# A change to a kernel

A Trainium2 kernel in Tile. Each change is traced through the code before it is run; then its result is given, and at the end why.

## The inputs

From the reference program:

~~~python
D_MODEL = 1024
BATCH = 1
SEQ = 1024
DEPTH = 2
GRID_W = 64
CTX_LEN = 256
HEAD_DIM = 64
ATTN_SCALE = HEAD_DIM ** -0.5
CONV_A_CH = D_MODEL // 2
CONV_A_WIDTH = 31
CONV_B_CH = D_MODEL // 2
CONV_B_WIDTH = 3
CONV_SPLITS = [CONV_A_CH, 2 * CONV_A_CH, 2 * CONV_A_CH + CONV_B_CH, 2 * CONV_A_CH + 2 * CONV_B_CH]
CONV_IN_COLS = 2 * CONV_A_CH + 3 * CONV_B_CH
CONV_OUT_ROWS = CONV_A_CH + CONV_B_CH
GQA_Q_HEADS = (D_MODEL // 2) // HEAD_DIM
GQA_KV_HEADS = GQA_Q_HEADS // 4
NA_HEADS = (D_MODEL // 2) // HEAD_DIM
NA_WIN_ROWS = 8
NA_WIN_COLS = 16
Q_BLOCK = 128
ROPE_THETA = 10000.0
ROPE_AXIS_DIM = HEAD_DIM // 2
Q_COLS_C = GQA_Q_HEADS * HEAD_DIM
KV_COLS_C = GQA_KV_HEADS * HEAD_DIM
COLS_D = NA_HEADS * HEAD_DIM
ATTN_SPLITS = [Q_COLS_C, Q_COLS_C + KV_COLS_C, Q_COLS_C + 2 * KV_COLS_C,
               Q_COLS_C + 2 * KV_COLS_C + COLS_D, Q_COLS_C + 2 * KV_COLS_C + 2 * COLS_D]
ATTN_IN_COLS = Q_COLS_C + 2 * KV_COLS_C + 3 * COLS_D
N_GROUPS = 4
~~~

The reference program's inputs, by name, type and shape:

~~~text
x: float32 [1, 1024, 1024]
c: float32 [1, 1024]
ctx: float32 [1, 256, 1024]
c_ctx: float32 [1024]
ada_w: float32 [2, 1024, 6144]
ada_b: float32 [2, 6144]
ln1_g: float32 [2, 1024]
ln1_b: float32 [2, 1024]
ln2_g: float32 [2, 1024]
ln2_b: float32 [2, 1024]
conv_w_in: float32 [1, 1024, 2560]
conv_w_out: float32 [1, 1024, 1024]
conv_a_dw_w: float32 [1, 31, 512]
conv_a_dw_b: float32 [1, 512]
conv_a_ln_g: float32 [1, 512]
conv_a_ln_b: float32 [1, 512]
conv_b_dw_w: float32 [1, 3, 512]
attn_w_in: float32 [1, 1024, 2304]
attn_w_out: float32 [1, 1024, 1024]
q_norm_g: float32 [1, 64]
k_norm_g: float32 [1, 64]
na_rel_bias: float32 [1, 8, 15, 31]
router_w1: float32 [2, 1024, 4]
router_b1: float32 [2, 4]
router_w2: float32 [2, 1024, 32]
router_b2: float32 [2, 32]
expert_w_gate: float32 [2, 32, 1024, 512]
expert_w_up: float32 [2, 32, 1024, 512]
expert_w_down: float32 [2, 32, 512, 1024]
~~~

## The kernel

This version passes the check below. Parts that the changes do not touch are left out, as marked.

~~~python
from contextlib import ExitStack
import numpy as np
import concourse.bass as bass
import concourse.tile as tile
from concourse import mybir
F32 = mybir.dt.float32
F32R = mybir.dt.float32r
BF = mybir.dt.bfloat16
I32 = mybir.dt.int32
AF = mybir.ActivationFunctionType
OP = mybir.AluOpType
AX = mybir.AxisListType
ET = mybir.EngineType
PS = bass.MemoryType.PSUM
DR = bass.MemoryType.DRAM
D = 1024
NL, NC = 1024, 256
NT = NL + NC
E = 32
ALPHA = 4.0 ** 0.25
LN_EPS = 1e-5
RMS_EPS = 1e-6
SCALE = 64 ** -0.5
NEG = -1e30
class Ctx:
    def __init__(self, nc, tc):
        self.nc, self.tc, self.bufs, self.sfx = nc, tc, {}, ""
    def buf(self, name, shape, dt, n=2, ps=False):
        if self.sfx and name in ("sel", "gf", "gi_i", "xg", "xT"):
            name, n = name + self.sfx, {"xT": 2, "gf": 2}.get(name, 1)
        if name not in self.bufs:
            pool = self.mps if ps else self.mp
            self.bufs[name] = [0, [pool.tile(list(shape), dt, name=f"{name}{i}") for i in range(n)]]
        b = self.bufs[name]
        b[0] += 1
        return b[1][b[0] % len(b[1])]
    def piece(self):
        t = self.ring[self.ring_i % len(self.ring)]
        self.ring_i += 1
        return t
NFIRST = 2
HEAVY, LIGHT = 7, 3
def step_of_rank():
    steps = list(range(NFIRST))
    rest = list(range(NFIRST, E))
    heavy, light = rest[:HEAVY], rest[HEAVY:]
    order = []
    for h in heavy:
        order += light[:LIGHT] + [h]
        light = light[LIGHT:]
    order = steps + order + light
    inv = [0] * E
    for i, r in enumerate(order):
        inv[r] = i
    return inv
def consts(K):
    nc, p = K.nc, K.cp
    K.iota_f = p.tile([128, 128], F32, name="iota_f")
    nc.gpsimd.iota(K.iota_f, pattern=[[1, 128]], base=0, channel_multiplier=0, allow_small_or_imprecise_dtypes=True)
    jp = p.tile([128, 128], F32, name="jp")
    nc.gpsimd.iota(jp, pattern=[[1, 128]], base=0, channel_multiplier=-1, allow_small_or_imprecise_dtypes=True)
    K.ident = p.tile([128, 128], F32, name="ident")
    nc.vector.tensor_scalar(K.ident, jp, 0.0, None, op0=OP.is_equal)
    K.before = p.tile([128, 128], BF, name="before")
    nc.vector.tensor_scalar(K.before, jp, 0.0, None, op0=OP.is_gt)
    K.ones_b = p.tile([128, 128], BF, name="ones_b")
    nc.vector.memset(K.ones_b, 1.0)
    K.onesf = p.tile([128, 64], F32, name="onesf")
    nc.vector.memset(K.onesf, 1.0)
    K.mean5 = p.tile([128, 128], F32, name="mean5")
    nc.vector.memset(K.mean5, 1.0 / 512.0)
    K.eps = p.tile([128, 2], F32, name="eps")
    nc.vector.memset(K.eps[:, 0:1], LN_EPS)
    nc.vector.memset(K.eps[:, 1:2], RMS_EPS)
    K.pcol = p.tile([128, 1], F32, name="pcol")
    nc.gpsimd.iota(K.pcol, pattern=[[1, 1]], base=0, channel_multiplier=1, allow_small_or_imprecise_dtypes=True)
    K.qcol = p.tile([128, 1], F32, name="qcol")
    K.hcol = p.tile([128, 1], F32, name="hcol")
    for q in range(4):
        nc.vector.memset(K.qcol[32 * q:32 * q + 32], float(q))
        nc.vector.memset(K.hcol[32 * q:32 * q + 32], float(q // 2))
    K.rep = {}
    for r in (2, 4):
        v = p.tile([128, r, 128 // r], BF, name=f"rep{r}")
        for q in range(r):
            nc.vector.tensor_scalar(v[:, q], jp[:, 0:128 // r], 0.0, None, op0=OP.is_equal)
        K.rep[r] = v.rearrange("p r n -> p (r n)")
    K.thr = p.tile([128, 9], F32, name="thr")
    nc.gpsimd.iota(K.thr, pattern=[[128, 9]], base=128, channel_multiplier=0, allow_small_or_imprecise_dtypes=True)
    K.R = p.tile([128, 10, E, 4], BF, name="R")
    nc.vector.memset(K.R, 1.0)
    nc.vector.tensor_copy(K.R[:, :, :, 0], K.pcol[:, :, None].to_broadcast([128, 10, E]))
    for t in range(10):
        nc.vector.memset(K.R[:, t, :, 1], float(t))
    K.dcol = p.tile([128, 1], F32, name="dcol")
    K.order = p.tile([128, E], F32, name="order")
    for r, i in enumerate(step_of_rank()):
        nc.vector.memset(K.order[:, r:r + 1], float(i))
    K.bonus = p.tile([128, E], F32, name="bonus")
    nc.vector.tensor_scalar(K.bonus, K.iota_f[:, 0:E], -1.0, float(E - 1), op0=OP.mult, op1=OP.add)
    for e in range(NFIRST):
        nc.vector.memset(K.bonus[:, e:e + 1], 1e6 * (NFIRST - e))
    K.posm = p.tile([128, 10, E], F32, name="posm")
    K.gates = p.tile([128, 10, 2], F32, name="gates")
    K.meta = p.tile([1, 4 * E], I32, name="meta")
    K.fcnt = p.tile([128, E], F32, name="fcnt")
def ada(K, l, third):
    nc, a = K.nc, K.a
    with K.tc.tile_pool(name="ada", bufs=1) as p, K.tc.tile_pool(name="adaps", bufs=1, space=PS) as pp:
        ab = p.tile([128, 512], F32, name="ab")
        for j in range(4):
            c0 = third * 2048 + j * 512
            nc.scalar.dma_start(ab[32 * j:32 * j + 32], a["adab"][l:l + 1, c0:c0 + 512].partition_broadcast(32))
        ps = pp.tile([128, 512], F32, name="adp")
        for i in range(4):
            w = K.piece()
            nc.sync.dma_start(w, a["adaw"][l, third, i])
            wv = w.rearrange("p (k n) -> p k n", k=2)
            for kk in range(2):
                k = 2 * i + kk
                for j in range(4):
                    nc.tensor.matmul(ps[32 * j:32 * j + 32], K.sT[:, k], wv[:, kk, 512 * j:512 * j + 512],
                                     start=(k == 0), stop=(k == 7))
        s = p.tile([128, 512], F32, name="ads")
        nc.vector.tensor_tensor(s, ps, ab, op=OP.add)
        if third == 0:
            pt = pp.tile([128, 4, 128], F32, name="adt")
            for i in range(4):
                nc.tensor.transpose(pt[:, i], s[:, 128 * i:128 * i + 128], K.ident)
            K.cols[l] = K.cp.tile([128, 4, 4, 2], F32, name=f"cols{l}")
            nc.vector.tensor_copy(K.cols[l], pt.rearrange("p i (j r) -> p i j r", j=4)[:, :, :, 0:2])
            nc.vector.tensor_scalar(K.cols[l][:, :, 2:4], K.cols[l][:, :, 2:4], 1.0, None, op0=OP.add)
        else:
            for m in range(2):
                for j in range(4):
                    c0 = third * 2048 + j * 512
                    nc.gpsimd.dma_start(K.adad[l, m:m + 1, c0:c0 + 512], s[32 * j + m:32 * j + m + 1])
def col(K, l, m, what, k):
    j, i = divmod(k, 4)
    return K.cols[l][:, i, 2 * what + j, m:m + 1]
def row_bc(K, pool, l, m, what, name):
    t = pool.tile([128, D], F32, name=name)
    K.nc.gpsimd.dma_start(t, K.adad[l, m:m + 1, what * D:what * D + D].partition_broadcast(128))
    return t
def ln_core(K, p, u, n):
    nc = K.nc
    st = p.tile([128, 2, 6], F32, name="ln_st")
    for i in range(2):
        nc.vector.bn_stats(st[:, i], u[:, 512 * i:512 * i + 512])
    mv = p.tile([128, 2], F32, name="ln_mv")
    nc.vector.bn_aggr(mv, st)
    r = p.tile([128, 2], F32, name="ln_r")
    nc.scalar.activation(r[:, 0:1], mv[:, 1:2], AF.Sqrt, bias=K.eps[:, 0:1])
    nc.vector.reciprocal(r[:, 0:1], r[:, 0:1])
    nc.vector.scalar_tensor_tensor(r[:, 1:2], mv[:, 0:1], -1.0, r[:, 0:1], op0=OP.mult, op1=OP.mult)
    nc.scalar.activation(n, u, AF.Identity, bias=r[:, 1:2], scale=r[:, 0:1])
class Post:
    def __init__(K_self, K, l, p, pp):
        s = K_self
        nc, a = K.nc, K.a
        s.K, s.l, s.p, s.pp = K, l, p, pp
        s.lg = p.tile([128, 10, 36], F32, name="lg", bufs=1)
        s.rw = p.tile([128, 8, 64], F32, name="rw", bufs=1)
        nc.scalar.dma_start(s.rw, a["rw"][l])
        s.rb = p.tile([128, 36], F32, name="rb", bufs=1)
        nc.scalar.dma_start(s.rb, a["rb"][l])
        s.g = p.tile([128, D], F32, name="ln1g", bufs=1)
        nc.scalar.dma_start(s.g, a["lnp"][l, 0:1].partition_broadcast(128))
        s.b = p.tile([128, D], F32, name="ln1b", bufs=1)
        nc.scalar.dma_start(s.b, a["lnp"][l, 1:2].partition_broadcast(128))
        s.m = None
    def cond(s, m):
        if s.m == m:
            return
        K, p, nc = s.K, s.p, s.K.nc
        s.m = m
        s.g1 = row_bc(K, p, s.l, m, 2, "g1")
        s.sh2 = row_bc(K, p, s.l, m, 3, "sh2")
        s.sc2 = row_bc(K, p, s.l, m, 4, "sc2")
        nc.vector.tensor_scalar(s.sc2, s.sc2, 1.0, None, op0=OP.add)
    def tile(s, t, y, x):
        K, p, pp, nc = s.K, s.p, s.pp, s.K.nc
        v = nc.vector
        u = p.tile([128, D], F32, name="u")
        for o in range(2):
            v.tensor_tensor(u[:, 512 * o:512 * o + 512], y[o], s.g1[:, 512 * o:512 * o + 512], op=OP.mult)
        v.scalar_tensor_tensor(u, x, ALPHA, u, op0=OP.mult, op1=OP.add)
        n = p.tile([128, D], F32, name="n")
        ln_core(K, p, u, n)
        v.tensor_tensor(n, n, s.g, op=OP.mult)
        v.tensor_tensor(n, n, s.b, op=OP.add)
        nc.scalar.dma_start(K.x1d[128 * t:128 * t + 128], n)
        h = p.tile([128, D], F32, name="h2")
        v.tensor_tensor(h, n, s.sc2, op=OP.mult)
        v.tensor_tensor(h, h, s.sh2, op=OP.add)
        nc.scalar.dma_start(K.h2d[128 * t:128 * t + 128], h)
        hT = p.tile([128, 8, 128], F32, name="h2T")
        for i in range(2):
            pt = pp.tile([128, 4, 128], F32, name="ptp")
            for k in range(4):
                c = 128 * (4 * i + k)
                nc.tensor.transpose(pt[:, k], h[:, c:c + 128], K.ident)
            nc.scalar.activation(hT[:, 4 * i:4 * i + 4], pt, AF.Copy)
        pl = pp.tile([128, 128], F32, name="pl")
        for k in range(8):
            nc.tensor.matmul(pl[0:64], s.rw[:, k], hT[:, k], start=(k == 0), stop=(k == 7))
        lt = p.tile([64, 128], F32, name="lt")
        v.tensor_copy(lt, pl[0:64])
        pq = pp.tile([128, 64], F32, name="pq")
        nc.tensor.transpose(pq, lt, K.ident[0:64, 0:64])
        v.tensor_tensor(s.lg[:, t], pq[:, 0:36], s.rb, op=OP.add)
PADA, PADB = 15, 1
LATA, CTXA, WA = 0, NL + 2 * PADA, NL + NC + 2 * PADA
LATB, CTXB, WB = 0, NL + 2 * PADB, NL + NC + 2 * PADB
CH = [(0, 512, 0), (512, 512, 0), (1024, 256, 1)]
def conv_layer(K):
    nc, tc, a = K.nc, K.tc, K.a
    v = nc.vector
    with ExitStack() as st:
        yp = st.enter_context(tc.tile_pool(name="yp", bufs=1))
        yT = yp.tile([128, 8, NT], F32, name="yT")
        with ExitStack() as s1:
            hp = s1.enter_context(tc.tile_pool(name="hp", bufs=1))
            wp = s1.enter_context(tc.tile_pool(name="cw", bufs=2))
            pp = s1.enter_context(tc.tile_pool(name="cps", bufs=1, space=PS))
            hT = hp.tile([128, 8, NT], F32, name="hT")
            for k in range(8):
                x = wp.tile([128, 1340], F32, name="pad", bufs=4)[:, :NT]
                nc.scalar.dma_start(x, a["xT"][:, k])
                for m, (c0, n) in enumerate(((0, NL), (NL, NC))):
                    v.tensor_scalar(hT[:, k, c0:c0 + n], x[:, c0:c0 + n], col(K, 0, m, 1, k), col(K, 0, m, 0, k),
                                    op0=OP.mult, op1=OP.add)
            small = {}
            for nm, n in (("dwa", 124), ("dba", 4), ("lga", 4), ("lba", 4), ("dwb", 12)):
                small[nm] = hp.tile([128, n], F32, name=nm)
                nc.scalar.dma_start(small[nm], a[nm])
            acc = hp.tile([128, 4, WA], F32, name="acc")
            def mm(ps, w, c, c0, n):
                for k in range(8):
                    nc.tensor.matmul(ps[:, :n], w[:, k, 128 * c:128 * c + 128], hT[:, k, c0:c0 + n],
                                     start=(k == 0), stop=(k == 7))
            for g in range(4):
# ... lines 243 to 246 left out
                pad = wp.tile([128, 1340], F32, name="pad", bufs=4)
# ... lines 248 to 250 left out
                for c0, n, m in CH:
                    pv = pp.tile([128, 512], F32, name="pv", bufs=2)
                    pg = pp.tile([128, 512], F32, name="pg", bufs=2)
                    mm(pg, w, 1, c0, n)
                    mm(pv, w, 0, c0, n)
                    sg = wp.tile([128, 512], F32, name="sg")
# ... lines 257 to 260 left out
                if g == 3:
# ... lines 262 to 264 left out
                    for d in range(1, 31):
                        tp = wp.tile([128, WA], F32, name="tap", bufs=1)
# ... lines 267 to 274 left out
            for g in range(4):
# ... lines 276 to 278 left out
                pad = wp.tile([128, 1340], F32, name="pad", bufs=4)
# ... lines 280 to 282 left out
                for c0, n, m in CH:
                    pv = pp.tile([128, 512], F32, name="pv", bufs=2)
                    pg = pp.tile([128, 512], F32, name="pg", bufs=2)
                    mm(pg, w, 1, c0, n)
                    mm(pv, w, 2, c0, n)
                    sg = wp.tile([128, 512], F32, name="sg")
# ... lines 289 to 291 left out
                cb = wp.tile([128, 1340], F32, name="pad", bufs=4)[:, :WB]
# ... lines 293 to 296 left out
                for c0, n, m in CH:
                    pv = pp.tile([128, 512], F32, name="pv", bufs=2)
# ... lines 299 to 301 left out
            for c0, n, m in CH:
                o = c0 if m == 0 else CTXA
                pm = pp.tile([128, 512], F32, name="pm")
                for g in range(4):
                    nc.tensor.matmul(pm[:, :n], K.mean5, acc[:, g, o:o + n], start=(g == 0), stop=(g == 3))
                pw = pp.tile([128, 512], F32, name="pw")
                for g in range(4):
                    v.tensor_tensor(acc[:, g, o:o + n], acc[:, g, o:o + n], pm[:, :n], op=OP.subtract)
                    sq = wp.tile([128, 512], F32, name="sg")
                    nc.scalar.activation(sq[:, :n], acc[:, g, o:o + n], AF.Square)
                    nc.tensor.matmul(pw[:, :n], K.mean5, sq[:, :n], start=(g == 0), stop=(g == 3))
                rs = wp.tile([128, 512], F32, name="rs")
# ... lines 314 to 327 left out
        p = st.enter_context(tc.tile_pool(name="post", bufs=2))
        pp = st.enter_context(tc.tile_pool(name="postps", bufs=1, space=PS))
# ... lines 330 to 332 left out
def mix_out(K, ps, yT, wo, T, xrow, pp, p):
    nc = K.nc
    for t in range(T):
        ps.cond(0 if t < 8 else 1)
        x = p.tile([128, D], F32, name="xres")
# ... lines 338 to 340 left out
        for o in range(2):
            y = pp.tile([128, 512], F32, name=f"py{o}", bufs=2)
# ... lines 343 to 346 left out
        ps.tile(t, ys, x)
def route(K, lg, T, p, pp):
# ... lines 349 to 353 left out
    def tl(shape, name, dt=F32):
        return p.tile(shape, dt, name="r_" + name, bufs=1)
# ... lines 356 to 364 left out
    x1 = tl([128, T, 4], "x1")
    v.tensor_scalar(x1, e1, 1.0, -64.0, op0=OP.is_ge, op1=OP.mult)
    v.tensor_tensor(x1, x1, K.iota_f[:, None, 0:4].to_broadcast([128, T, 4]), op=OP.add)
    gi = tl([128, T], "gi")
    v.tensor_reduce(gi, x1, axis=AX.X, op=OP.min)
    oh = tl([128, T, 4], "oh")
    v.tensor_tensor(oh, x1, gi[:, :, None].to_broadcast([128, T, 4]), op=OP.is_equal)
    pen = tl([128, T, 4], "pen")
    v.tensor_scalar(pen, oh, 1.0, 1e30, op0=OP.subtract, op1=OP.mult)
    lm = tl([128, T, E], "lm")
    g4 = "p t (g j) -> p t g j"
    v.tensor_tensor(lm.rearrange(g4, g=4), l2.rearrange(g4, g=4), oh[:, :, :, None].to_broadcast([128, T, 4, 8]),
                    op=OP.mult)
    v.tensor_tensor(lm.rearrange(g4, g=4), lm.rearrange(g4, g=4), pen[:, :, :, None].to_broadcast([128, T, 4, 8]),
                    op=OP.add)
    M = tl([128, T, E], "M", BF)
    hot, vals = [], []
    for k in range(2):
        mv = tl([128, T], f"mv{k}")
        v.tensor_reduce(mv, lm, axis=AX.X, op=OP.max)
        xi = tl([128, T, E], f"xi{k}")
        v.tensor_tensor(xi, lm, mv[:, :, None].to_broadcast([128, T, E]), op=OP.is_equal)
        v.scalar_tensor_tensor(xi, xi, -64.0, K.iota_f[:, None, 0:E].to_broadcast([128, T, E]), op0=OP.mult, op1=OP.add)
        mi = tl([128, T], f"mi{k}")
        v.tensor_reduce(mi, xi, axis=AX.X, op=OP.min)
        h = tl([128, T, E], f"h{k}")
        v.tensor_tensor(h, xi, mi[:, :, None].to_broadcast([128, T, E]), op=OP.is_equal)
        if k == 0:
            v.scalar_tensor_tensor(lm, h, -3e30, lm, op0=OP.mult, op1=OP.add)
        vals.append(mv)
        hot.append(h)
    v.tensor_tensor(M, hot[0], hot[1], op=OP.add)
    ps0 = pp.tile([128, T, E], F32, name="pl")
    for t in range(T):
        nc.tensor.matmul(ps0[:, 0], K.ones_b, M[:, t], start=(t == 0), stop=(t == T - 1))
    cnt0 = tl([128, E], "cnt0")
    v.tensor_copy(cnt0, ps0[:, 0])
    d = tl([128, T], "d")
    v.tensor_tensor(d, vals[1], vals[0], op=OP.subtract)
    nc.scalar.activation(d, d, AF.Exp)
    key = tl([128, E], "key")
    v.scalar_tensor_tensor(key, cnt0, 32.0, K.bonus, op0=OP.mult, op1=OP.add)
    big = tl([128, E, E], "big")
    v.tensor_tensor(big, key[:, None, :].to_broadcast([128, E, E]), key[:, :, None].to_broadcast([128, E, E]),
                    op=OP.is_gt)
    rank = tl([128, E], "rank")
    v.tensor_reduce(rank, big, axis=AX.X, op=OP.add)
    io = K.iota_f[:, 0:E]
    v.tensor_tensor(big, rank[:, :, None].to_broadcast([128, E, E]), io[:, None, :].to_broadcast([128, E, E]),
                    op=OP.is_equal)
    v.tensor_tensor(big, big, K.order[:, None, :].to_broadcast([128, E, E]), op=OP.mult)
    step = tl([128, E], "step")
    v.tensor_reduce(step, big, axis=AX.X, op=OP.add)
    stepb = step[:, None, :].to_broadcast([128, T, E])
    for k in range(2):
        v.tensor_tensor(hot[k], hot[k], stepb, op=OP.mult)
        mi = tl([128, T], f"mi{k}")
        v.tensor_reduce(mi, hot[k], axis=AX.X, op=OP.add)
        v.tensor_tensor(hot[k], io[:, None, :].to_broadcast([128, T, E]), mi[:, :, None].to_broadcast([128, T, E]),
                        op=OP.is_equal)
    v.tensor_tensor(M, hot[0], hot[1], op=OP.add)
    v.tensor_copy(K.R[:, :T, :, 2], hot[1])
    ps = pp.tile([128, T, E], F32, name="ptp")
    nc.tensor.matmul(ps, K.before, M, start=True, stop=True)
    ps2 = pp.tile([128, T, E], F32, name="pl")
    nc.tensor.matmul(ps2, K.ones_b, M, start=True, stop=True)
    run = tl([128, T + 1, E], "run")
    v.memset(run[:, 0], 0.0)
    for t in range(T):
        v.tensor_tensor(run[:, t + 1], run[:, t], ps2[:, t], op=OP.add)
    cnt = run[:, T]
    v.tensor_tensor(posm, run[:, :T], ps, op=OP.add)
    f9 = tl([128, E, 9], "f9")
    v.tensor_tensor(f9, cnt[:, :, None].to_broadcast([128, E, 9]), K.thr[:, None, :].to_broadcast([128, E, 9]),
                    op=OP.is_gt)
    nf = tl([128, E], "nf")
    v.tensor_reduce(nf, f9, axis=AX.X, op=OP.add)
    v.tensor_scalar(K.fcnt, nf, 128.0, None, op0=OP.mult)
    tail = tl([128, E], "tail")
    v.tensor_tensor(tail, cnt, K.fcnt, op=OP.subtract)
    v.tensor_tensor(posm, posm, K.fcnt[:, None, :].to_broadcast([128, T, E]), op=OP.subtract)
    off = tl([128, T, E], "off")
    v.tensor_scalar(off, M, 1.0, 1e5, op0=OP.subtract, op1=OP.mult)
    v.tensor_tensor(posm, posm, off, op=OP.add)
    mt = tl([128, 4, E], "mt")
    v.tensor_scalar(mt[:, 0], tail, 0.0, None, op0=OP.is_gt)
    v.scalar_tensor_tensor(mt[:, 1], tail, 32.0, mt[:, 0], op0=OP.is_gt, op1=OP.add)
    v.scalar_tensor_tensor(mt[:, 2], tail, 64.0, mt[:, 1], op0=OP.is_gt, op1=OP.add)
    v.tensor_scalar(mt[:, 1], nf, 0.0, 4.0, op0=OP.is_gt, op1=OP.mult)
    v.tensor_tensor(mt[:, 0], mt[:, 1], mt[:, 2], op=OP.max)
    v.tensor_tensor(big, step[:, None, :].to_broadcast([128, E, E]), io[:, :, None].to_broadcast([128, E, E]),
                    op=OP.is_equal)
    v.tensor_tensor(big, big, io[:, None, :].to_broadcast([128, E, E]), op=OP.mult)
    v.tensor_reduce(mt[:, 1], big, axis=AX.X, op=OP.add)
    v.tensor_copy(mt[:, 3], nf)
    v.tensor_copy(K.meta, mt[0:1].rearrange("p a e -> p (a e)"))
    g = tl([128, T], "g")
    v.tensor_scalar(g, d, 1.0, None, op0=OP.add)
    v.reciprocal(g, g)
    v.tensor_tensor(gates[:, :, 0], g, pg, op=OP.mult)
    v.tensor_tensor(g, g, d, op=OP.mult)
    v.tensor_tensor(gates[:, :, 1], g, pg, op=OP.mult)
def sel(K, e, T, b=None, dcol=None):
    v = K.nc.vector
    pos = K.posm[:, :T, e]
    if b is not None or dcol is not None:
        pb = K.buf("pb", [128, 10], F32, 2)
        if dcol is not None:
            v.tensor_scalar(pb[:, :T], pos, dcol, None, op0=OP.add)
        else:
            v.tensor_scalar(pb[:, :T], pos, K.fcnt[:, e:e + 1], -128.0 * b, op0=OP.add, op1=OP.add)
        pos = pb[:, :T]
    s = K.buf("sel", [128, 10, 128], BF, 4)
    v.tensor_tensor(s[:, :T], K.iota_f[:, None, :].to_broadcast([128, T, 128]),
                    pos[:, :, None].to_broadcast([128, T, 128]), op=OP.is_equal)
    return s
def gidx(K, s, e, T):
    ps = K.buf("ps_i", [128, 4], F32, 1, True)
    for t in range(T):
        K.nc.tensor.matmul(ps, s[:, t], K.R[:, t, e, :], start=(t == 0), stop=(t == T - 1))
    return ps
def gather(K, e, T, s):
    nc, v = K.nc, K.nc.vector
    ps = gidx(K, s, e, T)
    g = K.buf("gf", [128, 4], F32, 4)
    v.tensor_copy(g, ps)
    gi = K.buf("gi_i", [128, 1], I32, 3)
    v.scalar_tensor_tensor(gi, g[:, 1:2], 128.0, g[:, 0:1], op0=OP.mult, op1=OP.add)
    xg = K.buf("xg", [128, D], F32, 2)
    nc.gpsimd.indirect_dma_start(out=xg, out_offset=None, in_=K.h2d,
                                 in_offset=bass.IndirectOffsetOnAxis(ap=gi[:, :1], axis=0))
    return xg, g
def scat_idx(K, g, T, rep, qc):
    v = K.nc.vector
    a = K.buf("sa", [128, 3], F32, 2)
    si = K.buf("si", [128, 1], I32, 2)
    v.scalar_tensor_tensor(a[:, 0:1], g[:, 1:2], 128.0, g[:, 0:1], op0=OP.mult, op1=OP.add)
    v.scalar_tensor_tensor(a[:, 1:2], g[:, 2:3], float(128 * T), a[:, 0:1], op0=OP.mult, op1=OP.add)
    v.scalar_tensor_tensor(a[:, 2:3], g[:, 3:4], -8192.0, a[:, 1:2], op0=OP.mult, op1=OP.add)
    if rep == 1:
        v.tensor_scalar(si, a[:, 2:3], 8192.0, None, op0=OP.add)
    else:
        v.tensor_scalar(a[:, 0:1], a[:, 2:3], 8192.0, float(rep), op0=OP.add, op1=OP.mult)
        v.tensor_scalar(si, a[:, 0:1], qc, None, op0=OP.add)
    return si
def transp(K, xg):
    nc = K.nc
    pt = K.buf("pt", [128, 8, 128], F32, 1, True)
    for k in range(8):
        nc.tensor.transpose(pt[:, k], xg[:, 128 * k:128 * k + 128], K.ident)
    xT = K.buf("xT", [128, 8, 128], F32, 2)
    nc.scalar.activation(xT[:, 0:4], pt[:, 0:4], AF.Copy)
    nc.vector.tensor_copy(xT[:, 4:8], pt[:, 4:8])
    return xT
def scatter(K, y, si, T, rep):
    n = 2 * 128 * T
    dst = K.ysk[0:n] if rep == 1 else K.ysk[0:n].rearrange("n (r d) -> (n r) d", r=rep)
    K.nc.gpsimd.indirect_dma_start(out=dst, out_offset=bass.IndirectOffsetOnAxis(ap=si[:, :1], axis=0), in_=y,
                                   in_offset=None, bounds_check=n * rep - 1, oob_is_err=False)
def arm(K, cls, xT, w, g, T, fill=None, late=None):
    nc, v = K.nc, K.nc.vector
    if cls:
        nc.scalar.preload_act_table(AF.Silu)
    rep = {0: 0, 1: 4, 2: 2, 3: 1}[cls]
    if cls == 3:
        G = K.buf("psG", [128, 512], F32, 1, True)
        U = K.buf("psU", [128, 512], F32, 1, True)
        for o, out in enumerate((G, U)):
            for k in range(8):
                nc.tensor.matmul(out, xT[:, k], w[k // 4][:, k % 4, 512 * o:512 * o + 512], start=(k == 0), stop=(k == 7))
        W = 512
    elif cls:
        n, W = 128 // rep, 512 // rep
        GU = K.buf("psG", [128, 512], F32, 1, True)[:, :2 * W].rearrange("p (g c) -> p g c", g=2)
        for k in range(8):
            wk = w[k // 4][:, k % 4].rearrange("p (g c) -> p g c", g=2)
            for j in range(rep):
                nc.tensor.matmul(GU[n * j:n * j + n], xT[:, k, 0:n], wk[:, :, W * j:W * j + W], start=(k == 0),
                                 stop=(k == 7))
        G, U = GU[:, 0], GU[:, 1]
    if cls:
        sg = K.buf("sg", [128, 512], F32, 1)
        h = K.buf("h", [128, 512], F32, 1)
        nc.scalar.activation(sg[:, :W], G, AF.Silu)
        v.tensor_tensor(h[:, :W], sg[:, :W], U, op=OP.mult)
    if rep > 1:
        gb = K.buf("gb", [128, 4], BF, 2)
        v.tensor_copy(gb, g)
        pr = K.buf("ps_i", [128, 4], F32, 1, True)
        nc.tensor.matmul(pr, K.rep[rep], gb, start=True, stop=True)
        g = K.buf("gs", [128, 4], F32, 2)
        v.tensor_copy(g, pr)
    if fill:
        fill()
    if cls:
        ph = K.buf("ph", [128, 4, 128], F32, 1, True)
        nch = W // 128
        for c in range(nch):
            nc.tensor.transpose(ph[:, c], h[:, 128 * c:128 * c + 128], K.ident)
        hT = K.buf("hT", [128, 4, 128], F32, 1)
        nc.scalar.activation(hT[:, :nch], ph[:, :nch], AF.Copy)
        si = scat_idx(K, g, T, rep, {1: None, 2: K.hcol, 4: K.qcol}[rep])
    if late:
        late()
    if not cls:
        return
    y = K.buf("y", [128, D], F32, 2)
    if rep == 1:
        for o in range(2):
            Y = K.buf(f"psY{o}", [128, 512], F32, 1, True)
            for c in range(4):
                nc.tensor.matmul(Y, hT[:, c], w[2][:, c, 512 * o:512 * o + 512], start=(c == 0), stop=(c == 3))
            if o:
                nc.scalar.activation(y[:, 512:], Y, AF.Copy)
            else:
                v.tensor_copy(y[:, :512], Y)
        scatter(K, y, si, T, 1)
    else:
        Wd = D // rep
        Y = K.buf("psY0", [128, 512], F32, 1, True)
        for j in range(rep):
            for c in range(nch):
                for q in range(rep):
                    nc.tensor.matmul(Y[n * q:n * q + n, :Wd], hT[:, c, n * j:n * j + n],
                                     w[2][:, j * nch + c, Wd * q:Wd * q + Wd], start=(j == 0 and c == 0),
                                     stop=(j == rep - 1 and c == nch - 1))
        v.tensor_copy(y[:, :Wd], Y[:, :Wd])
        scatter(K, y[:, :Wd], si, T, rep)
def vload(nc, ap, engs, lo, hi):
    return nc.values_load_multi_w_load_instructions(ap, engines=engs, min_val=lo, max_val=hi, bass_reorder=False)[1][0]
NRX = 5
NSTAT = 3
def experts(K, l, T):
    nc, tc = K.nc, K.tc
    A, B, W, SEL = {}, {}, {}, {}
    n_ring = len(K.ring)
    def meta(what, i, engs, lo, hi):
        c = what * E + i
        return vload(nc, K.meta[0:1, c:c + 1], engs, lo, hi)
    def stage_w(p0, p1):
        p = p0
        while p < min(p1, 3 * E):
            i = p // 3
            qs = range(p % 3, min(3, p1 - 3 * i))
            p += len(qs)
            for q in qs:
                W.setdefault(i, []).append(K.piece())
            if i < NFIRST:
                for q in qs:
                    nc.sync.dma_start(W[i][q], K.a["we"][l, i, q])
            else:
                arm_i = meta(0, i, [ET.SP], 0, 4)
                with tc.If(arm_i > 0):
                    e = meta(1, i, [ET.SP], 0, E - 1)
                    src = K.a["we"][l, bass.ds(e, 1)].rearrange("a q p n -> (a q) p n")
                    for q in qs:
                        nc.sync.dma_start(W[i][q], src[q])
    def wk(i):
        return [w.rearrange("p (k n) -> p k n", k=4) for w in W[i]]
    def stage_s(i):
        if i < E:
            SEL[i] = sel(K, i, T)
    def stage_a(i):
        if i < E:
            A[i] = gather(K, i, T, SEL[i])
    def stage_b(i):
        if i < E:
            B[i] = transp(K, A[i][0])
    def branches(it):
        keep = {k: b[0] for k, b in K.bufs.items()}
        for c in it:
            for k in K.bufs:
                K.bufs[k][0] = keep.get(k, 0)
            yield c
    def f_gather(i, b):
        K.sfx = "_f"
        r = gather(K, i, T, sel(K, i, T, b))
        K.sfx = ""
        return r
    def f_transp(xg):
        K.sfx = "_f"
        r = transp(K, xg)
        K.sfx = ""
        return r
    def whole(i, b, xT, g, nf):
        keep = {k: v[0] for k, v in K.bufs.items()}
        with tc.If(nf > b + 1) as cmp:
            if b + 1 < NSTAT:
                xg2, g2 = f_gather(i, b + 1)
                nxt = []
                arm(K, 3, xT, wk(i), g, T, fill=lambda: nxt.append(f_transp(xg2)))
                whole(i, b + 1, nxt[0], g2, nf)
            else:
                arm(K, 3, xT, wk(i), g, T)
                nc.vector.tensor_scalar(K.dcol, K.fcnt[:, i:i + 1], -128.0 * NSTAT, None, op0=OP.add)
                with tc.For_i(NSTAT, nf, 1):
                    K.sfx = "_f"
                    xg2, g2 = gather(K, i, T, sel(K, i, T, None, K.dcol))
                    nc.vector.tensor_scalar(K.dcol, K.dcol, -128.0, None, op0=OP.add)
                    xT2 = transp(K, xg2)
                    K.sfx = ""
                    arm(K, 3, xT2, wk(i), g2, T)
        for k in K.bufs:
            K.bufs[k][0] = keep.get(k, 0)
        with cmp.Else():
            arm(K, 3, xT, wk(i), g, T)
    stage_w(0, n_ring)
    for i in range(3):
        stage_s(i)
    stage_a(0)
    stage_a(1)
    stage_b(0)
    for i in range(E):
        which = meta(0, i, mybir.ALL_ENGINES, 0, 4)
        def fill():
            stage_a(i + 2)
            stage_b(i + 1)
        def late():
            stage_s(i + 3)
        xT, g = B[i], A[i][1]
        for c in branches(tc.Switch(which, 5)):
            if c < 4:
                arm(K, c, xT, wk(i), g, T, fill, late)
            else:
                nf = meta(3, i, mybir.ALL_ENGINES, 0, 9)
                tcl = meta(2, i, mybir.ALL_ENGINES, 0, 3)
                xg2, g2 = f_gather(i, 0)
                nxt = []
                def fill2():
                    fill()
                    nxt.append(f_transp(xg2))
                for cc in branches(tc.Switch(tcl, 4)):
                    if cc:
                        arm(K, cc, xT, wk(i), g, T, fill2, late)
                whole(i, 0, nxt[0], g2, nf)
        stage_w(3 * i + n_ring, 3 * i + 3 + n_ring)
def moe(K, l, T):
    tc = K.tc
    K.bufs = {}
    with tc.tile_pool(name="mp", bufs=1) as K.mp, tc.tile_pool(name="mps", bufs=1, space=PS) as K.mps:
        base = K.ring
        K.ring = base[K.ring_i % len(base):] + base[:K.ring_i % len(base)] + \
            [K.mp.tile([128, 4096], F32, name=f"ringx{i}") for i in range(NRX)]
        K.ring_i = 0
        with tc.manual_schedule():
            experts(K, l, T)
        K.ring, K.ring_i = base, 0
def norm2(K, l, T, out):
    nc, tc, a = K.nc, K.tc, K.a
    v = nc.vector
    with tc.tile_pool(name="n2", bufs=2) as p:
        g = p.tile([128, D], F32, name="ln2g", bufs=1)
        nc.scalar.dma_start(g, a["lnp"][l, 2:3].partition_broadcast(128))
        b = p.tile([128, D], F32, name="ln2b", bufs=1)
        nc.scalar.dma_start(b, a["lnp"][l, 3:4].partition_broadcast(128))
        g2 = [row_bc(K, p, l, m, 5, f"g2_{m}") for m in range(2 if T > 8 else 1)]
        for t in range(T):
            y = p.tile([128, 2, D], F32, name="yy")
            nc.sync.dma_start(y, K.ysk[0:256 * T].rearrange("(k t p) d -> t p k d", k=2, p=128)[t])
            x = p.tile([128, D], F32, name="x1")
            nc.scalar.dma_start(x, K.x1d[128 * t:128 * t + 128])
            s = p.tile([128, D], F32, name="s")
            v.tensor_scalar(s, y[:, 0], K.gates[:, t, 0:1], None, op0=OP.mult)
            v.scalar_tensor_tensor(s, y[:, 1], K.gates[:, t, 1:2], s, op0=OP.mult, op1=OP.add)
            v.tensor_tensor(s, s, g2[0 if t < 8 else 1], op=OP.mult)
            v.scalar_tensor_tensor(s, x, ALPHA, s, op0=OP.mult, op1=OP.add)
            n = p.tile([128, D], F32, name="n")
            ln_core(K, p, s, n)
            v.tensor_tensor(n, n, g, op=OP.mult)
            v.tensor_tensor(n, n, b, op=OP.add)
            nc.scalar.dma_start(out[128 * t:128 * t + 128], n)
def split(K, p, z, n, dup, name):
    nc = K.nc
    r = 2 if dup else 1
    s = p.tile([128, n, 2 * r, 64], F32R, name=name)
    nc.scalar.activation(s[:, :, 0:r], z[:, :, None, :].to_broadcast([128, n, r, 64]), AF.Copy)
    nc.vector.tensor_tensor(s[:, :, r:2 * r], z[:, :, None, :].to_broadcast([128, n, r, 64]),
                            s[:, :, 0:r].bitcast(F32), op=OP.subtract)
    return s
def rms_rope(K, p, z, n, gain, rope):
    nc, v = K.nc, K.nc.vector
    z3 = z.rearrange("p (n d) -> p n d", d=64)
    sq = p.tile([128, 8, 64], F32, name="rr_sq", bufs=1)[:, :n]
    nc.scalar.activation(sq, z3, AF.Square)
    ss = p.tile([128, 8], F32, name="rr_ss")[:, :n]
    v.tensor_reduce(ss, sq, axis=AX.X, op=OP.add)
    nc.scalar.activation(ss, ss, AF.Sqrt, scale=1.0 / 64.0, bias=K.eps[:, 1:2])
    v.reciprocal(ss, ss)
    q = p.tile([128, 8, 64], F32, name="rr_q", bufs=1)[:, :n]
    v.tensor_tensor(q, z3, ss[:, :, None].to_broadcast([128, n, 64]), op=OP.mult)
    v.tensor_tensor(q, q, gain[:, None, :].to_broadcast([128, n, 64]), op=OP.mult)
    if rope is None:
        return q
    c, s = rope
    o = p.tile([128, 8, 64], F32, name="rr_o", bufs=1)[:, :n]
    w = p.tile([128, 8, 64], F32, name="rr_w", bufs=1)[:, :n]
    q5 = q.rearrange("p n (a h d) -> p n a h d", a=2, h=2)
    w5 = w.rearrange("p n (a h d) -> p n a h d", a=2, h=2)
    s4 = s.rearrange("p (a h d) -> p a h d", a=2, h=2)
    for h in range(2):
        for ax in range(2):
            v.tensor_tensor(w5[:, :, ax, h], q5[:, :, ax, 1 - h],
                            s4[:, ax, h][:, None, :].to_broadcast([128, n, 16]), op=OP.mult)
    v.tensor_tensor(o, q, c[:, None, :].to_broadcast([128, n, 64]), op=OP.mult)
    v.tensor_tensor(o, o, w, op=OP.add)
    return o
def attn_layer(K):
    nc, tc, a = K.nc, K.tc, K.a
    v = nc.vector
    with ExitStack() as st:
        with ExitStack() as s1:
            gp = s1.enter_context(tc.tile_pool(name="gq", bufs=1))
            Qs = gp.tile([128, 8, NL], F32R, name="Qs")
            Ks = gp.tile([128, 2, 2, NT], F32R, name="Ks")
            Vc = gp.tile([128, 10, 128], F32, name="Vc")
            with ExitStack() as s2:
                hp = s2.enter_context(tc.tile_pool(name="ah", bufs=1))
                p = s2.enter_context(tc.tile_pool(name="aw", bufs=2))
                pp = s2.enter_context(tc.tile_pool(name="aps", bufs=2, space=PS))
                hT = hp.tile([128, 8, NT], F32, name="ahT")
                rope = hp.tile([128, 8, 2, 64], F32, name="rope")
                nc.scalar.dma_start(rope, a["rope"])
                qkg = hp.tile([128, 2, 64], F32, name="qkg")
                nc.scalar.dma_start(qkg, a["qkg"])
                for t in range(10):
                    m = 0 if t < 8 else 1
                    x = p.tile([128, D], F32, name="x2")
                    nc.scalar.dma_start(x, K.x2d[128 * t:128 * t + 128])
                    for i in range(2):
                        pt = pp.tile([128, 4, 128], F32, name="apt")
                        for k in range(4):
                            c = 128 * (4 * i + k)
                            nc.tensor.transpose(pt[:, k], x[:, c:c + 128], K.ident)
                        for k in range(4):
                            kk = 4 * i + k
                            v.tensor_scalar(hT[:, kk, 128 * t:128 * t + 128], pt[:, k], col(K, 1, m, 1, kk),
                                            col(K, 1, m, 0, kk), op0=OP.mult, op1=OP.add)
                def proj(w, n, t):
                    ps = pp.tile([128, 512], F32, name="apz")
                    for k in range(8):
                        nc.tensor.matmul(ps[:, :n], hT[:, k, 128 * t:128 * t + 128], w[:, k], start=(k == 0),
                                         stop=(k == 7))
                    return ps[:, :n]
                def weights(i, n):
                    w = K.piece()
                    nc.sync.dma_start(w[:, :8 * n], a["wat"][i][:, :8 * n])
                    return w[:, :8 * n].rearrange("p (k n) -> p k n", k=8)
                def to_cols(s, dst, nb):
                    for i0 in range(0, nb, 4):
                        pt = pp.tile([128, 4, 128], F32, name="apt")
                        c = min(4, nb - i0)
                        for i in range(c):
                            nc.tensor.transpose(pt[:, i], s[:, i0 + i].bitcast(F32), K.ident)
                        dst(i0, c, pt[:, :c])
# ... lines 819 to 834 left out
                for i in range(3):
                    w = weights(2 + i, 512)
                    for t in range(8 if i == 0 else 10):
                        z = proj(w, 512, t)
                        zs = p.tile([128, 512], F32, name="zs")
# ... lines 840 to 848 left out
        p = st.enter_context(tc.tile_pool(name="post1", bufs=2))
        pp = st.enter_context(tc.tile_pool(name="postps1", bufs=1, space=PS))
        ps = Post(K, 1, p, pp)
        def oload(t):
            o = p.tile([128, 8, 128], F32, name="ol")
            nc.sync.dma_start(o, K.od[:, :, 128 * t:128 * t + 128].rearrange("c p n -> p c n"))
            return o
        mix_out(K, ps, oload, wo, 8, lambda t: K.x2d[128 * t:128 * t + 128], pp, p)
        route(K, ps.lg, 8, p, pp)
def attend(K, p, pp, Sm, nk, s_scale, PT, j, sums):
    nc, v = K.nc, K.nc.vector
    mx = p.tile([128, 2], F32, name="mx", bufs=4)
    v.tensor_reduce(mx[:, 0:1], Sm, axis=AX.X, op=OP.max)
    v.tensor_scalar(mx[:, 1:2], mx[:, 0:1], -s_scale, None, op0=OP.mult)
    P = p.tile([128, nk], F32, name="P")
    nc.scalar.activation(P, Sm, AF.Exp, bias=mx[:, 1:2], scale=s_scale, accum_out=sums)
    for i0 in range(0, nk // 128, 4):
        c = min(4, nk // 128 - i0)
        pt = pp.tile([128, 4, 128], F32, name="ppt", bufs=1)
# ... lines 868 to 874 left out
def out_pair(K, p, pp, PT, nch, vof, sums, dst):
    nc, v = K.nc, K.nc.vector
    O = pp.tile([128, 2, 128], F32, name="pO", bufs=1)
# ... lines 878 to 880 left out
    rc = p.tile([128, 2], F32, name="rc")
    v.reciprocal(rc, sums)
    dg = p.tile([128, 2, 128], F32, name="dg")
# ... lines 884 to 886 left out
    rb = p.tile([128, 128], F32, name="rb")
    nc.scalar.activation(rb, O[:, 1], AF.Copy)
    o = p.tile([128, 128], F32, name="o_pair")
    v.tensor_tensor(o, O[:, 0], rb, op=OP.mult)
    nc.sync.dma_start(dst, o)
def gqa(K, Qs, Ks, Vc):
    nc, tc = K.nc, K.tc
    with tc.tile_pool(name="ga", bufs=2) as p, tc.tile_pool(name="gps", bufs=2, space=PS) as pp:
        for t in range(8):
            for c in range(4):
                kv = c // 2
                PT = p.tile([128, 2, 10, 128], F32, name="PT")
                sums = p.tile([128, 2], F32, name="sums")
                for j in range(2):
                    h = 2 * c + j
                    S = pp.tile([128, NT], F32, name="S")
# ... lines 903 to 908 left out
def na_rows(t):
    if t < 2:
        return 0, 4
    if t > 5:
        return 4, 4
    return t - 2, 5
def na(K):
    nc, tc, a = K.nc, K.tc, K.a
    v = nc.vector
    with tc.tile_pool(name="nv", bufs=1) as vp, tc.tile_pool(name="na", bufs=2) as p, tc.tile_pool(name="nps", bufs=2, space=PS) as pp:
        Vd = vp.tile([128, 10, 512], F32, name="Vd")
        nc.scalar.dma_start(Vd, K.zd[2].rearrange("(t p) n -> p t n", p=128))
        for c in range(4):
            Q = p.tile([128, 2, NL], F32R, name="nQ", bufs=1)
            Kk = p.tile([128, 2, 2, NT], F32R, name="nK", bufs=1)
            bias = p.tile([128, 2, 1536], F32, name="nb", bufs=1)
            nc.scalar.dma_start(bias, a["nab"][:, 2 * c:2 * c + 2])
            for i in range(2):
                for t in range(8 if i == 0 else 10):
                    z = p.tile([128, 128], F32, name="nz", bufs=3)
# ... lines 929 to 932 left out
                    pt = pp.tile([128, 4, 128], F32, name="ppt", bufs=1)
# ... lines 934 to 937 left out
            for t in range(8):
# ... lines 939 to 944 left out
                PT = p.tile([128, 2, 7, 128], F32, name="nPT")
                sums = p.tile([128, 2], F32, name="sums")
                for j in range(2):
                    S = pp.tile([128, 3, 512], F32, name="nS")
# ... lines 949 to 953 left out
                    SS = p.tile([128, 896], F32, name="SS")
# ... lines 955 to 962 left out
def body(nc, tc, a, out, dbg=None):
    K = Ctx(nc, tc)
    K.a = a
    with ExitStack() as st:
        K.cp = st.enter_context(tc.tile_pool(name="cp", bufs=1))
        rp = st.enter_context(tc.tile_pool(name="ringp", bufs=1))
        dp = st.enter_context(tc.tile_pool(name="dram", bufs=1, space=DR))
        K.ring, K.ring_i = [rp.tile([128, 4096], F32, name=f"ring{i}") for i in range(3)], 0
        def dram(name, shape):
            return dbg[name] if dbg and name in dbg else dp.tile(shape, F32, name=name)
        K.x1d = dram("x1d", [NT, D])
        K.h2d = dram("h2d", [NT, D])
        K.ysk = dram("ysk", [2 * NT, D])
        K.x2d = dram("x2d", [NT, D])
        K.zd = dram("zd", [3, NT, 512])
        K.od = dram("od", [8, 128, NL])
        K.adad = dram("adad", [2, 2, 6 * D])
        consts(K)
        K.cols = {}
        cc = K.cp.tile([128, 8, 2], F32, name="cc")
        nc.scalar.dma_start(cc, a["cc"])
        K.sT = K.cp.tile([128, 8, 32], F32, name="sT")
# ... lines 985 to 996 left out
def layout(i):
# ... lines 998 to 1000 left out
    r["xr"] = f(xr)
    r["xT"] = f(xr.T.reshape(8, 128, NT).transpose(1, 0, 2))
    r["cc"] = f(np.stack([i["c"][0], i["c_ctx"]], -1).reshape(8, 128, 2).transpose(1, 0, 2))
    r["adaw"] = f(i["ada_w"].reshape(2, 4, 2, 128, 3, 2048).transpose(0, 4, 1, 3, 2, 5)).reshape(2, 3, 4, 128, 4096)
# ... lines 1005 to 1057 left out
def kernel(**inputs):
# ... lines 1059 to 1063 left out
    for name, v in arrays.items():
        feed[f"in_{name}_dram"] = v
        a[name] = nc.dram_tensor(f"in_{name}_dram", v.shape, mybir.dt.from_np(v.dtype), kind="ExternalInput").ap()
    out = nc.dram_tensor("out_0_dram", (NL, D), F32, kind="ExternalOutput").ap()
# ... lines 1068 to 1072 left out
~~~

## The check

Each version is built for the chip and then run in the instruction-level simulator with its race detector on. The run must end, and the outputs must be finite and agree with the reference within bounds. A version can fail by a data race, a semaphore race, a deadlock, NaN or inf, wrong values, a read of memory that it has not written, or a refusal by the build. The simulator fills memory that was never written with NaN and refuses most reads of bytes that still belong to an earlier tile. Tile gives a tile its slot at its first write; tiles of one tag take their slots in the order in which the code first writes them, while other ready work may be reordered; a deadlock over slots is found when the kernel is built. The race detector takes semaphore waits and drains, with what follows from them, as order. Queue order serves between TensorE's matmuls and transposes, except in the row-tile case below; on another engine it does not order a compute instruction's write after an earlier compute instruction's read, whatever the distance. It also counts as data races, when nothing orders them, two engines on one PSUM bank and 32-partition quadrant, reads included; two matmuls from different row tiles of one tiling mode into one bank and quadrant; and two Pool instructions in which different Q7 cores both read or both write the same 16 partitions, the cores being counted from each operand's start partition. A wait on an engine's compute instruction covers its earlier compute instructions. Most reads of SBUF or PSUM bytes last written under another tensor's name are refused, padding included.

## Change 1, to the kernel above

~~~diff
--- before.py
+++ after.py
@@ -27,7 +27,7 @@
         self.nc, self.tc, self.bufs, self.sfx = nc, tc, {}, ""
     def buf(self, name, shape, dt, n=2, ps=False):
         if self.sfx and name in ("sel", "gf", "gi_i", "xg", "xT"):
-            name, n = name + self.sfx, {"xT": 2, "gf": 2}.get(name, 1)
+            name, n = name + self.sfx, {"xT": 2, "gf": 2, "xg": 1, "sel": 1, "gi_i": 2}[name]
         if name not in self.bufs:
             pool = self.mps if ps else self.mp
             self.bufs[name] = [0, [pool.tile(list(shape), dt, name=f"{name}{i}") for i in range(n)]]
@@ -474,7 +474,7 @@
         else:
             v.tensor_scalar(pb[:, :T], pos, K.fcnt[:, e:e + 1], -128.0 * b, op0=OP.add, op1=OP.add)
         pos = pb[:, :T]
-    s = K.buf("sel", [128, 10, 128], BF, 4)
+    s = K.buf("sel", [128, 10, 128], BF, 3)
     v.tensor_tensor(s[:, :T], K.iota_f[:, None, :].to_broadcast([128, T, 128]),
                     pos[:, :, None].to_broadcast([128, T, 128]), op=OP.is_equal)
     return s
@@ -486,18 +486,18 @@
 def gather(K, e, T, s):
     nc, v = K.nc, K.nc.vector
     ps = gidx(K, s, e, T)
-    g = K.buf("gf", [128, 4], F32, 4)
+    g = K.buf("gf", [128, 4], F32, 5)
     v.tensor_copy(g, ps)
-    gi = K.buf("gi_i", [128, 1], I32, 3)
+    gi = K.buf("gi_i", [128, 1], I32, 4)
     v.scalar_tensor_tensor(gi, g[:, 1:2], 128.0, g[:, 0:1], op0=OP.mult, op1=OP.add)
-    xg = K.buf("xg", [128, D], F32, 2)
+    xg = K.buf("xg", [128, D], F32, 3)
     nc.gpsimd.indirect_dma_start(out=xg, out_offset=None, in_=K.h2d,
                                  in_offset=bass.IndirectOffsetOnAxis(ap=gi[:, :1], axis=0))
     return xg, g
 def scat_idx(K, g, T, rep, qc):
     v = K.nc.vector
-    a = K.buf("sa", [128, 3], F32, 2)
-    si = K.buf("si", [128, 1], I32, 2)
+    a = K.buf("sa", [128, 3], F32, 4)
+    si = K.buf("si", [128, 1], I32, 4)
     v.scalar_tensor_tensor(a[:, 0:1], g[:, 1:2], 128.0, g[:, 0:1], op0=OP.mult, op1=OP.add)
     v.scalar_tensor_tensor(a[:, 1:2], g[:, 2:3], float(128 * T), a[:, 0:1], op0=OP.mult, op1=OP.add)
     v.scalar_tensor_tensor(a[:, 2:3], g[:, 3:4], -8192.0, a[:, 1:2], op0=OP.mult, op1=OP.add)
@@ -568,7 +568,7 @@
         late()
     if not cls:
         return
-    y = K.buf("y", [128, D], F32, 2)
+    y = K.buf("y", [128, D], F32, 3)
     if rep == 1:
         for o in range(2):
             Y = K.buf(f"psY{o}", [128, 512], F32, 1, True)
@@ -624,9 +624,13 @@
     def stage_s(i):
         if i < E:
             SEL[i] = sel(K, i, T)
+    heavy = {0} | set(step_of_rank()[NFIRST:NFIRST + HEAVY])
+    F0 = {}
     def stage_a(i):
         if i < E:
             A[i] = gather(K, i, T, SEL[i])
+            if i in heavy:
+                F0[i] = f_gather(i, 0, "_h")
     def stage_b(i):
         if i < E:
             B[i] = transp(K, A[i][0])
@@ -636,8 +640,8 @@
             for k in K.bufs:
                 K.bufs[k][0] = keep.get(k, 0)
             yield c
-    def f_gather(i, b):
-        K.sfx = "_f"
+    def f_gather(i, b, sfx="_f"):
+        K.sfx = sfx
         r = gather(K, i, T, sel(K, i, T, b))
         K.sfx = ""
         return r
@@ -669,18 +673,18 @@
         with cmp.Else():
             arm(K, 3, xT, wk(i), g, T)
     stage_w(0, n_ring)
+    for i in range(4):
+        stage_s(i)
     for i in range(3):
-        stage_s(i)
-    stage_a(0)
-    stage_a(1)
+        stage_a(i)
     stage_b(0)
     for i in range(E):
         which = meta(0, i, mybir.ALL_ENGINES, 0, 4)
         def fill():
-            stage_a(i + 2)
+            stage_a(i + 3)
             stage_b(i + 1)
         def late():
-            stage_s(i + 3)
+            stage_s(i + 4)
         xT, g = B[i], A[i][1]
         for c in branches(tc.Switch(which, 5)):
             if c < 4:
@@ -688,7 +692,7 @@
             else:
                 nf = meta(3, i, mybir.ALL_ENGINES, 0, 9)
                 tcl = meta(2, i, mybir.ALL_ENGINES, 0, 3)
-                xg2, g2 = f_gather(i, 0)
+                xg2, g2 = F0[i] if i in heavy else f_gather(i, 0)
                 nxt = []
                 def fill2():
                     fill()
~~~

### Trace

1. The hunks, in order.
- `Ctx.buf`: suffixed names get counts from a full table; `gi_i_f` goes from 1 to 2 tiles, and a new suffix gets `gf` 2, `xg` 1, `sel` 1, `gi_i` 2.
- `sel`: ring 4 to 3 tiles of [128,10,128] bf16.
- `gather`: `gf` 4 to 5, `gi_i` 3 to 4, `xg` 2 to 3.
- `scat_idx`: `sa`, `si` 2 to 4.
- `arm`: `y` 2 to 3.
- `stage_a`: for steps in `heavy`, an early `f_gather(i, 0, "_h")` stored in `F0`; new tiles `sel_h0`, `gf_h0..1`, `gi_i_h0..1`, `xg_h0`; shares `pb` and PSUM `ps_i0`.
- `f_gather`: suffix parameter.
- Prologue and loop: `stage_s` for 0..3, `stage_a` for 0..2; `fill` runs `stage_a(i + 3)`, `late` runs `stage_s(i + 4)`.
- Branch 4 takes `F0[i]` for heavy steps.

2. Does the table lookup miss a key? The guard admits `"sel", "gf", "gi_i", "xg", "xT"`, and all five are keys. `f_gather` is defined after `stage_a` but before the first call. Closed.

3. How does `buf` pick a tile? `b[0] += 1` then `b[1][b[0] % len(b[1])]`. The tiles are made once, each under its own name in a `bufs=1` pool, so reuse overwrites the same tile. Nothing keeps an old value alive; a later read in program order sees the latest write. `branches` resets counters per branch, so each loop trip advances `sel` by one.

4. The `sel` ring, 3 tiles, in the prologue `for i in range(4): stage_s(i)`:
- `SEL[0]`: counter 1, `sel1`.
- `SEL[1]`: counter 2, `sel2`.
- `SEL[2]`: counter 3, `sel0`.
- `SEL[3]`: counter 4, `sel1`.

The write is `v.tensor_tensor(s[:, :T], K.iota_f..., pos..., op=OP.is_equal)`. The first reader of `SEL[0]` is `gather(K, i, T, SEL[i])` in `stage_a(0)`, which comes after all four `stage_s` calls. Is `SEL[0]` still step 0's selection then? It is `sel1`, last written with `K.posm[:, :T, 3]`. `gidx` therefore computes `matmul(ps, s[:, t], K.R[:, t, e, :])` with step 3's one-hot and `e = 0`. Columns 0, 1 and 3 of `R` do not depend on e, so `g` holds the token row, tile and valid flag of step 3's tokens. Column 2 is `hot[1]` at step 0, which is 1 only where the token's second choice is step 0.

5. What follows from that? `gi = g[:,1]*128 + g[:,0]` is a valid row of `K.h2d` (0 for empty rows), so the gather is in bounds and finite. At trip 0 the arm runs expert 0's weights on step 3's tokens and scatters to `K.ysk` rows `k*128*T + token`. The tail tokens of step 0 get no row written by step 0. With `tail = cnt - fcnt` and `nf` counting `cnt > 128, 256, ...`, the tail holds 1 to 128 tokens whenever expert 0 has any. The code treats step 0 as heavy (`heavy = {0} | ...`, `lo..hi` of `nf` up to 9); the count itself depends on the data.

6. Does another step fill those `ysk` rows? Row (k, token) is written only by the step that is the token's k-th choice. The misdirected scatter writes rows of step 3's tail tokens only: row k=1 if the second choice is step 0, otherwise k=0. It could cover a missing row only for a token in both tails with step 0 as second choice. For the other tail tokens of step 0 the row stays unwritten. `norm2` then loads `K.ysk[0:256 * T]` whole: `nc.sync.dma_start(y, K.ysk[0:256 * T].rearrange(...)[t])`. In the first layer `ysk` is a fresh DRAM tile, `dram("ysk", [2 * NT, D])`. The end of `body` is left out; the printed lines show no clearing of `ysk`. So the load touches memory never written, which the simulator holds as NaN.

7. Is that met as a refused read or as NaN? The bytes belong to no earlier tile and carry no other tensor's name, and unwritten memory is filled with NaN. If the load itself is not stopped, the NaN moves into `yy`, then `v.tensor_scalar(s, y[:, 0], K.gates[:, t, 0:1], ...)`, `ln_core` and `K.x2d`. Layer 1 would then project those rows to keys and values, and softmax would spread NaN over queries. The fault class is a read of never-written memory by the DMA, with NaN as its visible result.

8. Steady state of `sel`. `SEL[j]` sits at `(j+1) % 3`. Trip 0: `fill` reads `SEL[3]` = `sel1` (correct), `late` writes `SEL[4]` = `sel2`, whose `SEL[1]` was read in the prologue. Trip 10: reads `SEL[13]` = `sel2`, writes `SEL[14]` = `sel0`. Trip 27 writes `SEL[31]`, trip 28 reads it. Only step 0 is damaged.

9. `xg`, 3 tiles: `A[j]` at `(j+1) % 3`. Trip i writes `A[i+3]` into the tile of `A[i]`, transposed in trip i-1 (or by `stage_b(0)`), then `stage_b(i + 1)` reads a different tile. `gf`, 5 tiles: `A[i]`..`A[i+3]` are four live values, so `scat_idx` still reads the right `g`. Both hold.

10. The heavy set. `order` is 0, 1, then three light and one heavy repeated, so ranks 2..8 land on steps 5, 9, 13, 17, 21, 25, 29, and `heavy` = {0, 5, 9, ..., 29}. `xg_h0` is single. `F0[0]` is written in the prologue, read at trip 0 by `f_transp(xg2)`; `F0[5]` is written at trip 2. `F0[5]` is read at trip 5, `F0[9]` written at trip 6. The spacing of 4 exceeds the lead of 3, so no overwrite precedes its read. `gf_h` alternates two tiles. Each `fill` is traced in branches 0 to 3 and, in branch 4, for each nonzero `cc`, with reset counters, giving the same `A`, `B` and `F0` tiles.

11. If `nf` is 0 for a heavy step, is the early gather legal? `pos + fcnt` equals the tail selection, indices stay in range, and the result is unused. `ps_i0` is written by TensorE and copied by VectorE in sequence, with Tile tracking the tile; no new PSUM tile is added.

12. SBUF growth per partition: `sel` −2560 B, `xg` +4096, `y` +4096, `xg_h` +4096, `sel_h` +2560, small tiles under 1 KiB; about +12.5 KiB. Printed total during `moe`: 8 ring pieces 131072; `sel` 7680, `sel_f` and `sel_h` 5120; `xg` five tiles 20480; `xT` four tiles 16384; `y` 12288; `sg`, `h`, `hT` 6144; sum 199168. The `cp` pool adds about 10 KiB: `iota_f`, `jp`, `ident`, `mean5` 2048, bf16 constants 1024, `R` 2560, `posm` 1280, `sT` 1024, `meta` 512, others about 1500, giving about 9950. With small `mp` tiles near 1200 the total is about 210300, against about 212992 (208 KiB, the Trainium skill, SBUF — State Buffer). It fits by roughly 2.6 KiB on printed lines; lines of `body` are left out, so a refusal remains possible.

13. Weighing. A space refusal would come first but the sum fits. The overwrite of `SEL[0]` by `SEL[3]` is certain on every schedule. It leaves `ysk` rows unwritten, so the damage is not merely finite. `norm2` loads them by DMA, and that load reads the NaN fill. The forecast is failure through those rows, most likely reported as NaN on the way, with a refused read next and a space refusal third.

Verdict before the run: it produces NaN or inf (chance of passing: 2 in 100).

### Result

The version produced NaN or inf.

~~~text
NonfiniteError: ysk_68 has 8192 nan elements, 3.125%
~~~

## Trying a fix

Steps 4 to 6 found it: `SEL[0]` and `SEL[3]` share `sel1`. The 8192 nan elements in `ysk_68` are 8 rows of `D` = 1024, and 3.125% makes the load 262144 elements, one `yy` tile. `stage_a(0)` has to run before `stage_s(3)`, with three tiles kept.

~~~diff
--- before.py
+++ after.py
@@ -674,8 +674,8 @@
             arm(K, 3, xT, wk(i), g, T)
     stage_w(0, n_ring)
-    for i in range(4):
+    for i in range(3):
         stage_s(i)
-    for i in range(3):
         stage_a(i)
+    stage_s(3)
     stage_b(0)
     for i in range(E):
~~~

Each selection is now read before its tile is rewritten: `SEL[3]` takes `sel1` only after `gather` has read `SEL[0]`. The counters enter the loop at the same values, so `SEL[i + 3]` is still read before `SEL[i + 4]` is written. No tile and no byte is added, and the build already accepted the space. What remains is a race or wrong value that the NaN hid, perhaps around `F0` or the deeper rings; their spacing holds when recounted, so this weighs little. Chance of passing: 88 in 100.

The patched version passed the check.

The run confirms that reading `SEL[0]` before `stage_s(3)` clears the failure; it was not run on a chip. The patch cures the fault and keeps the three-tile ring, the lead of three gathers and the early `F0` gathers. It gives up only the queueing of the selections ahead of the first gathers. No other printed ring shows the slip. The added `F0` path and the deeper rings passed together, and no run tested one of them alone.

## Why change 1 failed

The deciding rule comes from the code: a `buf` tile is one tile made once, and a reader traced after a later write to it sees that write. Tile orders the accesses as traced and does not bring back the overwritten selection. The earlier kernel made three prologue selections into four tiles, so none collided.

The fault is program order, so a chip would also leave step 0's uncovered tail tokens with stale `ysk` rows instead of their expert output (not run).

The trace in hindsight. Step 4 decided it with the ring count, and steps 5 and 6 followed it to unwritten `ysk` rows. Step 6 is false in one clause: the misdirected scatter can cover the missing row of a token in both tails whichever choice step 0 is, since column 2 of `R` at `e = 0` gives k=1 where step 0 is the second choice and k=0 where it is the first. Step 5's claim that step 0 writes no row for its tail tokens has the same exception. The conclusion stands for the other tail tokens.

The sums in step 12 recount: 199168 for the large tiles, net growth 12288 B plus small tiles. Its `cp` and small-tile figures are estimates, and `body` is partly left out; that the kernel was built and run settles that it fits. Step 6 rested on left-out lines not clearing `ysk`, which the NaN settles. The result also settles that the report is NaN, not a refused read. The message names `ysk` itself, so no run showed the spread through `ln_core` and attention in step 7. The patched version passed, which bears out step 8's count for the loop and the counts for `xg`, `gf` and `F0` in steps 9 and 10 together.

To carry over. When a change shrinks a hand-rotated buffer ring or deepens its prefetch, count the slot indices in the prologue separately from the steady state, and check that each slot's reader comes before the next write to that slot.
